# Modulation vectors on the Vector engine: row-dot products with an accumulator output in place of column sums and a TensorE fold, with new weight and condition layouts

A Trainium2 kernel in Tile, reviewed for correctness before it was run.

## The reference

~~~python
import math
import jax, jax.numpy as jnp
from jax import lax
import numpy as np
D_MODEL = 1024
BATCH = 1
SEQ = 128
DEPTH = 4
DEC_BATCH = 1
DEC_SEQ = 256
PAST_LEN = 128
GRID_W = 64
N_MIXERS = 3
N_LRU_LAYERS = (DEPTH + 2) // 3
N_SC_LAYERS = (DEPTH + 1) // 3
N_POOL_LAYERS = DEPTH // 3
D_RNN = D_MODEL
N_LRU_BLOCKS = 16
LRU_BLOCK = D_RNN // N_LRU_BLOCKS
LRU_CONV_W = 4
LRU_PAD_L = 2
LRU_PAD_R = 1
LRU_C = 8.0
SC_CONV_W = 3
POOL_WINDOWS = (2, 4, 8, 16)
N_POOL_GROUPS = 4
POOL_GROUP = D_MODEL // N_POOL_GROUPS
D_FF = 4 * D_MODEL
ALPHA = (2.0 * DEPTH) ** 0.25
BETA = (8.0 * DEPTH) ** -0.25
LN_EPS = 1e-5
kernel_name = 'hybrid_rglru_shortconv_pool_diffusion_step'
def layer_norm(x, g, b):
    xf = x.astype(jnp.float32)
    mu = jnp.mean(xf, axis=-1, keepdims=True)
    var = jnp.mean(jnp.square(xf - mu), axis=-1, keepdims=True)
    y = (xf - mu) * lax.rsqrt(var + LN_EPS)
    return (y * g.astype(jnp.float32) + b.astype(jnp.float32)).astype(x.dtype)
def depthwise_conv(x, w, pad_left, pad_right):
    return lax.conv_general_dilated(
        x, w[:, None, :].astype(x.dtype), window_strides=(1,),
        padding=[(pad_left, pad_right)],
        dimension_numbers=('NWC', 'WIO', 'NWC'),
        feature_group_count=x.shape[-1])
def linear_recurrence(a, u, h0):
    def combine(l, r):
        return l[0] * r[0], r[0] * l[1] + r[1]
    a_cum, u_cum = lax.associative_scan(combine, (a, u), axis=1)
    h = a_cum * h0[:, None, :] + u_cum
    return h, h[:, -1]
def rglru_direction(xc, w_a, b_a, w_x, b_x, lam, h0, reverse):
    bsz, T, _ = xc.shape
    xb = xc.reshape(bsz, T, N_LRU_BLOCKS, LRU_BLOCK)
    r = jax.nn.sigmoid(jnp.einsum('btnd,nde->btne', xb, w_a).reshape(bsz, T, D_RNN) + b_a)
    ig = jax.nn.sigmoid(jnp.einsum('btnd,nde->btne', xb, w_x).reshape(bsz, T, D_RNN) + b_x)
    log_a = (-LRU_C * r.astype(jnp.float32)) * jax.nn.softplus(-lam.astype(jnp.float32))
    a = jnp.exp(log_a)
    u = jnp.sqrt(-jnp.expm1(2.0 * log_a)) * (ig * xc).astype(jnp.float32)
    if reverse:
        a, u = a[:, ::-1], u[:, ::-1]
    h, h_last = linear_recurrence(a, u, h0.astype(jnp.float32))
    if reverse:
        h = h[:, ::-1]
    return h, h_last
def lru_mixer(x, w_in, conv_w, conv_b, w_a, b_a, w_x, b_x, lam, w_out, h0):
    gate, rec = jnp.split(x @ w_in, 2, axis=-1)
    xc = depthwise_conv(rec, conv_w, LRU_PAD_L, LRU_PAD_R) + conv_b
    h_f, s_f = rglru_direction(xc, w_a[0], b_a[0], w_x[0], b_x[0], lam[0], h0[:, 0], False)
    h_b, s_b = rglru_direction(xc, w_a[1], b_a[1], w_x[1], b_x[1], lam[1], h0[:, 1], True)
    y = jax.nn.gelu(gate) * (h_f + h_b).astype(x.dtype)
    return y @ w_out, jnp.stack([s_f, s_b], axis=1).astype(x.dtype)
def short_conv_mixer(x, w_in, conv_w, w_out):
    b_gate, c_gate, v = jnp.split(x @ w_in, 3, axis=-1)
    y = b_gate * depthwise_conv(c_gate * v, conv_w, 1, 1)
    return y @ w_out
def pool_mixer(x, w, scale):
    bsz, T, _ = x.shape
    xf = x.astype(jnp.float32)
    S = jnp.concatenate([jnp.zeros((bsz, 1, D_MODEL), jnp.float32), jnp.cumsum(xf, axis=1)], axis=1)
    t = jnp.arange(T)
    pooled = []
    for g, win in enumerate(POOL_WINDOWS):
        lo = jnp.clip(t - win // 2, 0, T)
        hi = jnp.clip(t + win - win // 2, 0, T)
        Sg = S[..., g * POOL_GROUP:(g + 1) * POOL_GROUP]
        s = jnp.take(Sg, hi, axis=1) - jnp.take(Sg, lo, axis=1)
        cnt = (hi - lo).astype(jnp.float32)
        pooled.append(s / cnt[None, :, None])
    d = (jnp.concatenate(pooled, axis=-1) - xf).astype(x.dtype)
    y = jnp.einsum('btgc,gcd->btgd', d.reshape(bsz, T, N_POOL_GROUPS, POOL_GROUP), w)
    return y.reshape(bsz, T, D_MODEL) * scale
def squared_relu_mlp(x, w1, b1, w2, b2):
    return jnp.square(jax.nn.relu(x @ w1 + b1)) @ w2 + b2
def grid_pos_embed(T):
    rows = T // GRID_W
    row = jnp.broadcast_to(jnp.arange(rows)[:, None], (rows, GRID_W)).reshape(-1).astype(jnp.float32)
    col = jnp.broadcast_to(jnp.arange(GRID_W)[None, :], (rows, GRID_W)).reshape(-1).astype(jnp.float32)
    nf = D_MODEL // 4
    freq = jnp.exp(-math.log(10000.0) * jnp.arange(nf, dtype=jnp.float32) / nf)
    ang_r = row[:, None] * freq
    ang_c = col[:, None] * freq
    return jnp.concatenate([jnp.sin(ang_r), jnp.cos(ang_r), jnp.sin(ang_c), jnp.cos(ang_c)], axis=-1)
def trunk(x, cond, h0_all, p):
    states = []
    for i in range(DEPTH):
        mod = jax.nn.silu(cond) @ p['w_mod'][i] + p['b_mod'][i]
        sh1, sc1, g1, sh2, sc2, g2 = jnp.split(mod[:, None, :], 6, axis=-1)
        h = x * (1 + sc1) + sh1
        kind, j = i % N_MIXERS, i // N_MIXERS
        if kind == 0:
            out, st = lru_mixer(h, p['lru_w_in'][j], p['lru_conv_w'][j], p['lru_conv_b'][j],
                                p['lru_w_a'][j], p['lru_b_a'][j], p['lru_w_x'][j], p['lru_b_x'][j],
                                p['lru_lambda'][j], p['lru_w_out'][j], h0_all[:, j])
            states.append(st)
        elif kind == 1:
            out = short_conv_mixer(h, p['sc_w_in'][j], p['sc_conv_w'][j], p['sc_w_out'][j])
        else:
            out = pool_mixer(h, p['pool_w'][j], p['pool_scale'][j])
        x = layer_norm(ALPHA * x + g1 * out, p['ln_g'][i, 0], p['ln_b'][i, 0])
        h = x * (1 + sc2) + sh2
        f = squared_relu_mlp(h, p['mlp_w1'][i], p['mlp_b1'][i], p['mlp_w2'][i], p['mlp_b2'][i])
        x = layer_norm(ALPHA * x + g2 * f, p['ln_g'][i, 1], p['ln_b'][i, 1])
    return x, jnp.stack(states, axis=1)
def setup_inputs(seed: int = 0) -> dict:
    key = jax.random.key(seed)
    ks = jax.random.split(key, 32)
    f32 = jnp.float32
    def nrm(k, shape, s):
        return jax.random.normal(k, shape, f32) * s
    u = jax.random.uniform(ks[20], (N_LRU_LAYERS, 2, D_RNN), f32, minval=0.9, maxval=0.999)
    sig = u ** (1.0 / LRU_C)
    lam = jnp.log(sig) - jnp.log1p(-sig)
    return {
        'x_prompt': nrm(ks[0], (BATCH, SEQ, D_MODEL), 1.0),
        'x_sample': nrm(ks[1], (DEC_BATCH, DEC_SEQ, D_MODEL), 1.0),
        'state_lru': nrm(ks[2], (DEC_BATCH, N_LRU_LAYERS, 2, D_RNN), 0.5),
        'c': nrm(ks[3], (DEC_BATCH, D_MODEL), 1.0),
        'c_ctx': nrm(ks[4], (D_MODEL,), 1.0),
        'w_mod': nrm(ks[5], (DEPTH, D_MODEL, 6 * D_MODEL), D_MODEL ** -0.5),
        'b_mod': nrm(ks[6], (DEPTH, 6 * D_MODEL), 0.02),
        'ln_g': 1.0 + nrm(ks[7], (DEPTH, 2, D_MODEL), 0.02),
        'ln_b': nrm(ks[8], (DEPTH, 2, D_MODEL), 0.02),
        'mlp_w1': nrm(ks[9], (DEPTH, D_MODEL, D_FF), D_MODEL ** -0.5),
        'mlp_b1': nrm(ks[10], (DEPTH, D_FF), 0.02),
        'mlp_w2': nrm(ks[11], (DEPTH, D_FF, D_MODEL), BETA * D_FF ** -0.5),
        'mlp_b2': nrm(ks[12], (DEPTH, D_MODEL), 0.02),
        'lru_w_in': nrm(ks[13], (N_LRU_LAYERS, D_MODEL, 2 * D_RNN), D_MODEL ** -0.5),
        'lru_conv_w': nrm(ks[14], (N_LRU_LAYERS, LRU_CONV_W, D_RNN), LRU_CONV_W ** -0.5),
        'lru_conv_b': nrm(ks[15], (N_LRU_LAYERS, D_RNN), 0.02),
        'lru_w_a': nrm(ks[16], (N_LRU_LAYERS, 2, N_LRU_BLOCKS, LRU_BLOCK, LRU_BLOCK), LRU_BLOCK ** -0.5),
        'lru_b_a': nrm(ks[17], (N_LRU_LAYERS, 2, D_RNN), 0.02),
        'lru_w_x': nrm(ks[18], (N_LRU_LAYERS, 2, N_LRU_BLOCKS, LRU_BLOCK, LRU_BLOCK), LRU_BLOCK ** -0.5),
        'lru_b_x': nrm(ks[19], (N_LRU_LAYERS, 2, D_RNN), 0.02),
        'lru_lambda': lam,
        'lru_w_out': nrm(ks[21], (N_LRU_LAYERS, D_RNN, D_MODEL), BETA * D_RNN ** -0.5),
        'sc_w_in': nrm(ks[22], (N_SC_LAYERS, D_MODEL, 3 * D_MODEL), D_MODEL ** -0.5),
        'sc_conv_w': nrm(ks[23], (N_SC_LAYERS, SC_CONV_W, D_MODEL), SC_CONV_W ** -0.5),
        'sc_w_out': nrm(ks[24], (N_SC_LAYERS, D_MODEL, D_MODEL), BETA * D_MODEL ** -0.5),
        'pool_w': nrm(ks[25], (N_POOL_LAYERS, N_POOL_GROUPS, POOL_GROUP, POOL_GROUP), BETA * POOL_GROUP ** -0.5),
        'pool_scale': 1.0 + nrm(ks[26], (N_POOL_LAYERS, D_MODEL), 0.1),
    }
def reference(x_prompt, x_sample, state_lru, c, c_ctx, w_mod, b_mod, ln_g, ln_b,
              mlp_w1, mlp_b1, mlp_w2, mlp_b2,
              lru_w_in, lru_conv_w, lru_conv_b, lru_w_a, lru_b_a, lru_w_x, lru_b_x,
              lru_lambda, lru_w_out, sc_w_in, sc_conv_w, sc_w_out, pool_w, pool_scale):
    p = {
        'w_mod': w_mod, 'b_mod': b_mod, 'ln_g': ln_g, 'ln_b': ln_b,
        'mlp_w1': mlp_w1, 'mlp_b1': mlp_b1, 'mlp_w2': mlp_w2, 'mlp_b2': mlp_b2,
        'lru_w_in': lru_w_in, 'lru_conv_w': lru_conv_w, 'lru_conv_b': lru_conv_b,
        'lru_w_a': lru_w_a, 'lru_b_a': lru_b_a, 'lru_w_x': lru_w_x, 'lru_b_x': lru_b_x,
        'lru_lambda': lru_lambda, 'lru_w_out': lru_w_out,
        'sc_w_in': sc_w_in, 'sc_conv_w': sc_conv_w, 'sc_w_out': sc_w_out,
        'pool_w': pool_w, 'pool_scale': pool_scale,
    }
    h0_ctx = jnp.zeros((x_prompt.shape[0], N_LRU_LAYERS, 2, D_RNN), x_prompt.dtype)
    y_prompt, new_state_lru = trunk(x_prompt, c_ctx[None, :], h0_ctx, p)
    xs = x_sample + grid_pos_embed(x_sample.shape[1]).astype(x_sample.dtype)[None]
    y_sample, _ = trunk(xs, c, state_lru, p)
    return (y_prompt, y_sample, new_state_lru)
_drawn_inputs = setup_inputs
def setup_inputs(seed=0):
    import zlib
    import numpy as np
    out = dict(_drawn_inputs(seed))
    spreads = {}
    factors = {'mlp_b1': 4.834, 'mlp_b2': 3.475, 'lru_b_a': 8.0, 'lru_b_x': 8.0, 'pool_scale': 3.84}
    for name, (base, spread) in spreads.items():
        noise = np.random.default_rng([zlib.crc32(name.encode()), seed]).standard_normal(out[name].shape)
        drawn = base * np.exp(spread * noise) if base else spread * noise
        out[name] = __import__('jax').numpy.asarray(drawn.astype(out[name].dtype))
    for name, factor in factors.items():
        out[name] = (out[name] * factor).astype(out[name].dtype)
    return out
~~~

## The kernel before

This version passed the check below.

Parts that the change does not touch are left out, as marked.

~~~python
import heapq
import math
from contextlib import ExitStack, nullcontext
import numpy as np
import concourse.bass as bass
import concourse.tile as tile
from concourse import mybir
from concourse._compat import with_exitstack
F32 = mybir.dt.float32
F32R = mybir.dt.float32r
I32 = mybir.dt.int32
AF = mybir.ActivationFunctionType
ALU = mybir.AluOpType
P = 128
D = 1024
C = D // P
DEPTH = 4
TP = 128
TS = 256
T = TP + TS
DFF = 4 * D
ALPHA = (2.0 * DEPTH) ** 0.25
LN_EPS = 1e-5
GRID_W = 64
WINDOWS = (2, 4, 8, 16)
CONDS = ((0, TP), (TP, T))
LG = 388
LB = 392
LRU_SEG = ((0, TP, 0), (TP + 3, TP + 3 + TS, TP))
HG = 392
SCB = T + 3
PG = T + 8
PBUF = T + 24
BLK = 16
# ... lines 35 to 42 left out
ORD_LIN = [
# ... lines 44 to 46 left out
LIN_HEAD = (6, 4)
LIN_CUTS = ((7, 2, 3, 3, 1), (5, 3, 4, 3, 1))
_early, _late = range(6), (6, 7)
ORD_LOUT = (
# ... lines 51 to 58 left out
SC_M = [m for c in range(8) for m in (8 + c, 16 + c, c)]
ORD_SCIN = ktouter(SC_M[:4], K8) + mouter(SC_M[4:], K8)
ORD_OUT = mouter(range(8), K8)
ORD_POOL = [(2 * g + k, 2 * g + m) for g in range(4) for m in range(2) for k in range(2)]
SH1, SC1, G1, SH2, SC2, G2 = range(6)
ORD_MOD_PE = [
# ... lines 65 to 76 left out
ORD_MOD_DVE = [
# ... lines 78 to 81 left out
MOD_PE = {v: i for i, v in enumerate(ORD_MOD_PE)}
MOD_DVE = {v: i for i, v in enumerate(sum(ORD_MOD_DVE, []))}
PCOLS = {}
_n = 0
for _name, _w in (
    ("cond", C * 2),
    ("bmod0", 32),
    ("pos", 4 * 4 + 4 * GRID_W),
    ("bmod", DEPTH * 6 * 16),
    ("lng", DEPTH * 2 * C * 2),
    ("lnb", DEPTH * 2 * C * 2),
    ("b1", DEPTH * 32),
    ("b2", DEPTH * C * 2),
    ("cw", 2 * C * 4),
    ("cb", 2 * C),
    ("ba", 2 * C * 2),
    ("bx", 2 * C * 2),
    ("lam", 2 * C * 2),
    ("edge", 2 * C * 2 * 3),
    ("h0b", 2 * C),
    ("scw", C * 3),
    ("psc", C * 2),
    ("pedge", 64),
):
    PCOLS[_name] = (_n, _n + _w)
    _n += _w
NPAR = _n
NEARLY = PCOLS["pos"][1]
NSCR = 12 * LB
RAW_BUFS = 4
MARK = 2
W_BUFS = 4
@with_exitstack
def backbone_kernel(ctx, tc, xT, par, wmod0, wmodp, wmodv, w1, w2, lin, lgate, lout, scin, scout, poolw, y_out, st_out):
    nc = tc.nc
    act, vec, gp, pe = nc.scalar, nc.vector, nc.gpsimd, nc.tensor
    const = ctx.enter_context(tc.tile_pool(name="const", bufs=1))
    rawp = ctx.enter_context(tc.tile_pool(name="rawp", bufs=RAW_BUFS))
    wp = ctx.enter_context(tc.tile_pool(name="wp", bufs=W_BUFS))
    hidp = ctx.enter_context(tc.tile_pool(name="hidp", bufs=16))
    hp = ctx.enter_context(tc.tile_pool(name="hp", bufs=1))
    scr = ctx.enter_context(tc.tile_pool(name="scr", bufs=1))
    tmpp = ctx.enter_context(tc.tile_pool(name="tmpp", bufs=9))
    psp = ctx.enter_context(tc.tile_pool(name="psp", bufs=8, space=bass.MemoryType.PSUM))
    uid = [0]
    def nm(s):
        uid[0] += 1
        return f"{s}_{uid[0]}"
    def acc():
        return psp.tile([P, 512], F32, tag="acc", name=nm("acc"))
    def tmp(n=T):
        return tmpp.tile([P, LB], F32, tag="tmp", name=nm("tmp"))[:, :n]
    def cst(n, name, dt=F32):
        return const.tile([P, n], dt, tag=name, name=name)
    items = []
    def X(fn):
        items.append(("x", fn))
    def G(ap, fn):
        items.append(("g", ap, fn))
    def W(ap, tiles):
        raw = ["raw", ap, (len(tiles) + 7) // 8]
        for i in range(0, len(tiles), 8):
            items.append(("w", raw, i // 8, tiles[i : i + 8]))
    def SPLIT(*ks):
        items.append(("s", ks))
    tickno = [0]
    heap = []
    seq = [0]
    def defer(n, fn):
        seq[0] += 1
        heapq.heappush(heap, (tickno[0] + n, seq[0], fn))
# ... lines 153 to 156 left out
    def flush():
        while heap:
            heapq.heappop(heap)[2]()
    def mm3(ps, hi, lo, xs, first, last, lazy=None):
        xhi, xlo = xs
        pe.matmul(ps, lhsT=hi, rhs=xhi, start=first, stop=False)
        pe.matmul(ps, lhsT=lo, rhs=xhi, start=False, stop=False)
        late = lambda: pe.matmul(ps, lhsT=hi, rhs=xlo, start=False, stop=last)
        if lazy is None:
            late()
        else:
            lazy.append(late)
    def linear(blocks, order, rhs, done, kt, wide=0, grp=4, before=None):
        open_ = {}
        lazy, fin = [], []
        def make(i, k, m):
            def f(hi, lo):
                if before:
                    before(i)
                if m not in open_:
                    open_[m] = [acc(), 0]
                ps, cnt = open_[m]
                x = rhs(k, m)
                mm3(ps[:, : x[0].shape[-1]], hi, lo, x, cnt == 0, cnt == kt - 1, lazy if i < wide else None)
                open_[m][1] += 1
                if cnt == kt - 1:
# ... lines 183 to 191 left out
            return f
        for i in range(0, len(order), BLK):
            W(blocks[i // BLK], [make(i + t, k, m) for t, (k, m) in enumerate(order[i : i + BLK])])
    def split_hi_lo(src, hi, lo, on_lo=None):
        act.activation(hi, src, AF.Copy)
        (on_lo or vec).tensor_tensor(lo, src, hi.bitcast(F32), op=ALU.subtract)
    par_e = cst(NEARLY, "par_e")
    par_t = cst(NPAR, "par")
    def pv(name):
        a, b = PCOLS[name]
        return par_t[:, a:b]
    ones_s = cst(P, "ones_s")
    ones_m = cst(P, "ones_m")
    sil = const.tile([P, C, 32], F32, tag="sil", name="sil")
    sth = cst(C * 2, "sth")
    ag = cst(DEPTH * 2 * C * 2, "ag")
    ab = cst(DEPTH * 2 * C * 2, "ab")
    c8h = cst(32, "c8h")
    c8q = cst(32, "c8q")
    bah = cst(32, "bah")
    bxh = cst(32, "bxh")
    st = cst(32, "st")
    warm = cst(1, "warm")
    s1t = cst(T, "s1t")
    s2t = cst(T, "s2t")
    ssb = cst(T, "ssb")
    pick = cst(64, "pick")
    Xt = [cst(T, f"X{c}") for c in range(C)]
    modT = {}
    comb = {}
    def lnv(t, l, j):
        o = (l * 2 + j) * C * 2
        return t[:, o : o + C * 2]
    def col(t, c, k):
        i = 2 * c + k
        return t[:, i : i + 1]
    def lru_col(t, j, c, d):
        i = (j * C + c) * 2 + d
        return t[:, i : i + 1]
    def setup_params():
        nc.sync.dma_start(par_e, par[:, :NEARLY])
        loads(0, 1)
        vec.memset(sil, 0.0)
        cond = par_e[:, : C * 2]
        act.activation(sth, cond, AF.Tanh, scale=0.5)
        vec.tensor_scalar(sth, sth, 1.0, 0.5, op0=ALU.add, op1=ALU.mult)
        vec.tensor_tensor(
            sil[:, :, 0:2],
            sth.rearrange("p (c k) -> p c k", k=2),
            cond.rearrange("p (c k) -> p c k", k=2),
            op=ALU.mult,
        )
        gp.memset(pick, 0.0)
        gp.memset(pick[:, 0:1], 1.0)
        gp.memset(pick[:, 33:34], 1.0)
        gp.memset(ones_s, 1.0 / P)
        gp.memset(ones_m, 1.0 / D)
    def setup_late():
        gp.tensor_scalar(ag, pv("lng"), ALPHA, None, op0=ALU.mult)
        gp.tensor_scalar(ab, pv("lnb"), ALPHA, None, op0=ALU.mult)
        gp.tensor_scalar(bah, pv("ba"), 0.5, None, op0=ALU.mult)
        gp.tensor_scalar(bxh, pv("bx"), 0.5, None, op0=ALU.mult)
        lam = pv("lam")
        t = [cst(32, f"sp{i}") for i in range(6)]
        y, n, r, q, e, s2 = t
        mag = 12582912.0 + 127.0
        stt = vec.scalar_tensor_tensor
        vec.tensor_scalar(y, lam, -1.0, None, op0=ALU.mult)
        vec.tensor_tensor(y, y, lam, op=ALU.max)
        vec.tensor_scalar(y, y, 85.0, -1.0, op0=ALU.min, op1=ALU.mult)
        vec.tensor_scalar(n, y, 1.4426950408889634, mag, op0=ALU.mult, op1=ALU.add)
        vec.tensor_scalar(q, n, -mag, None, op0=ALU.add)
        stt(r, q, -0.693359375, y, op0=ALU.mult, op1=ALU.add)
        stt(r, q, 2.12194440e-4, r, op0=ALU.mult, op1=ALU.add)
        vec.tensor_scalar(q, r, 1.0 / 5040.0, None, op0=ALU.mult)
        for f in (720.0, 120.0, 24.0, 6.0, 2.0, 1.0):
            stt(q, q, 1.0 / f, r, op0=ALU.add, op1=ALU.mult)
        vec.tensor_scalar(e.bitcast(I32), n.bitcast(I32), 23, None, op0=ALU.logical_shift_left)
        stt(e, q, 1.0, e, op0=ALU.add, op1=ALU.mult)
# ... lines 271 to 285 left out
    def gemv(l, v):
        src = wmodp[MOD_PE[l, v]]
        def chunk(k):
            def f(raw):
                if k == 0:
                    gps[0] = acc()
                for i in range(2):
                    for j in range(4):
                        pe.matmul(
                            gps[0][32 * j : 32 * j + 32, :256],
                            lhsT=sil[:, 2 * k + i, :],
                            rhs=raw[:, 1024 * i + 256 * j : 1024 * i + 256 * j + 256],
                            start=(k == 0 and i == 0),
                            stop=(k == 3 and i == 1),
                            tile_position=(0, 32 * j),
                        )
                if k == 3:
                    ps = gps[0]
                    def end():
                        collect(l, v, ps[:, :256], 0)
                        finish(l, v)
                    if in_tail[0]:
                        done_later.append(end)
                    else:
                        end()
            return f
        return [(src[k], chunk(k)) for k in range(4)]
    def collect(l, v, ps, c0):
        if (l, v) not in modT:
            modT[l, v] = const.tile([P, 2 * C], F32, tag=f"m{l % 2}{v}", name=f"m{l}{v}")
        m = modT[l, v]
        n = ps.shape[-1]
        t = tmp(n)
        vec.transpose(t, ps)
        o = PCOLS["bmod"][0] + (l * 6 + v) * 2 * C + 2 * c0
        w = n // 16
        vec.tensor_tensor(
            m[:, 2 * c0 : 2 * c0 + w].rearrange("p (c k) -> p c k", k=2),
            t.rearrange("p (c k) -> p c k", k=32)[:, :, 0:2],
            par_t[:, o : o + w].rearrange("p (c k) -> p c k", k=2),
            op=ALU.add,
        )
    def finish(l, v):
        m = modT[l, v]
        n2 = 2 * C
        def ct(s):
            return const.tile([P, n2], F32, tag=f"{s}{l % 2}", name=f"{s}{l}")
        if v == G1:
            if l == 2:
                g1 = ct("g1")
                gp.tensor_tensor(g1, m, pv("psc"), op=ALU.mult)
                comb["g", 2 * l] = g1
            else:
                comb["g", 2 * l] = m
        elif v == G2:
            xb = ct("xbb")
            comb["g", 2 * l + 1] = m
            o = PCOLS["b2"][0] + l * n2
            gp.tensor_tensor(xb, m, par_t[:, o : o + n2], op=ALU.mult)
            gp.tensor_tensor(xb, xb, lnv(ab, l, 0), op=ALU.add)
            comb["xb", 2 * l + 1] = xb
        else:
            h = v // 3
            sh, one = modT.get((l, 3 * h)), modT.get((l, 3 * h + 1))
            if sh is None or one is None:
                return
            q = l - 1 + h
            sc, gg, bb = ct(f"sc{h}"), ct(f"gg{h}"), ct(f"bb{h}")
            g, b = lnv(pv("lng"), q, 1 - h), lnv(pv("lnb"), q, 1 - h)
            gp.tensor_scalar(sc, one, 1.0, None, op0=ALU.add)
            gp.tensor_tensor(gg, g, sc, op=ALU.mult)
            gp.tensor_tensor(bb, b, sc, op=ALU.mult)
            gp.tensor_tensor(bb, bb, sh, op=ALU.add)
            comb["h", 2 * l + h] = (gg, bb)
    def mac(vecs, first, step):
        t = scr.tile([P, NSCR], F32, tag="scr", name=nm("mac"))
        raw = [t[:, :2048], scr.tile([P, 6 * LB], F32, tag="xs", name=nm("macr"))]
        sums = [[t[:, 2048 + 1024 * i + 512 * k : 2560 + 1024 * i + 512 * k] for k in range(2)] for i in range(2)]
        blocks = [(v, h, b) for v in vecs for h in range(2) for b in range(2)]
        def fetch(i):
            if i < len(blocks):
                v, h, b = blocks[i]
                nc.sync.dma_start(raw[i % 2][:, :2048], wmodv[MOD_DVE[v], h, b])
        def one(i, q, k):
            a = sums[i // 2 % 2][k]
            x = raw[i % 2][:, 512 * q : 512 * q + 512]
            c = 4 * (i % 2) + q
            w = sil[:, c, k : k + 1]
            with tc.issue_after(hcur["end"].ins):
                if c == 0:
                    vec.tensor_scalar(a, x, w, None, op0=ALU.mult)
                else:
                    vec.scalar_tensor_tensor(a, x, w, a, op0=ALU.mult, op1=ALU.add)
        def close(i):
            (l, v), h, _ = blocks[i]
            ps = acc()
            for k in range(2):
                for j in range(4):
                    pe.matmul(
                        ps[32 * j : 32 * j + 32, :P],
                        lhsT=pick[:, 32 * k : 32 * k + 32],
                        rhs=sums[i // 2 % 2][k][:, P * j : P * j + P],
                        start=(k == 0),
                        stop=(k == 1),
                        tile_position=(0, 32 * j),
                    )
            collect(l, v, ps[:, :P], 4 * h)
            if h == 1:
                finish(l, v)
        fetch(0)
        fetch(1)
        at = lambda n: first + int(n * step)
        for i in range(len(blocks)):
            for q in range(4):
                for k in range(2):
                    defer(at(8 * i + 2 * q + k), lambda a=(i, q, k): one(*a))
            defer(at(8 * i + 8) + 2, lambda i=i: fetch(i + 2))
            if i % 2 == 1:
                defer(at(8 * i + 8) + 10, lambda i=i: close(i))
    first_mod = const.tile([P, 32], F32, tag="m00", name="m00")
    first_ps = [None]
    def gemv_first(h):
        def chunk(k):
            def f(raw):
                if k == 0:
                    first_ps[0] = acc()
                for i in range(4):
                    for j in range(4):
                        o = 512 * i + P * j
                        pe.matmul(
                            first_ps[0][32 * j : 32 * j + 32, :P],
                            lhsT=sil[:, 4 * k + i, :],
                            rhs=raw[:, o : o + P],
                            start=(k == 0 and i == 0),
                            stop=(k == 1 and i == 3),
                            tile_position=(0, 32 * j),
                        )
                if k == 1:
                    t = tmp(P)
                    vec.transpose(t, first_ps[0][:, :P])
                    sel = lambda x: x.rearrange("p (s c k) -> p s c k", s=2, k=2)[:, :, 2 * h : 2 * h + 2, :]
                    o = PCOLS["bmod0"][0]
                    vec.tensor_tensor(
                        sel(first_mod),
# ... lines 430 to 432 left out
                    )
                    one = first_mod[:, 16 + 4 * h : 20 + 4 * h]
                    vec.tensor_scalar(one, one, 1.0, None, op0=ALU.add)
            return f
        return [(wmod0[h, k], chunk(k)) for k in range(2)]
    gq = [q for v in ORD_MOD_PE for q in gemv(*v)]
    gpos = [0]
    def GV(n):
        for _ in range(n):
            if gpos[0] < len(gq):
                G(*gq[gpos[0]])
                gpos[0] += 1
    def parking(back):
        fetch, use = park()
        items.insert(len(items) - back, ("x", fetch))
        return use
    def spread(start, n):
        n = min(n, len(gq) - gpos[0])
        body = items[start:]
        del items[start:]
        at = [(i + 1) * len(body) // (n + 1) for i in range(n)]
        for i, it in enumerate(body):
            while at and at[0] <= i:
                at.pop(0)
                GV(1)
            items.append(it)
        GV(len(at))
    hcur = {"first": []}
    def resid(c, ps, g, segs=((0, TP, 0), (TP, T, TP))):
# ... lines 462 to 466 left out
    def ln_evac(idx, segs=((0, TP, 0), (TP, T, TP)), fast=False, late=False):
        sq = {}
        held = []
        s2eng = vec if fast else gp
        def done(c, ps):
            resid(c, ps, comb["g", idx], segs)
            if c == 0:
                defer(5 if late else 3, shift)
            elif 0 in sq:
                stat(c)
            else:
                held.append(c)
        def shift():
            pss = acc()
            pe.matmul(pss[:, :T], lhsT=ones_s, rhs=Xt[0], start=True, stop=True)
            act.activation(ssb, pss[:, :T], AF.Copy)
            for i in range(6 if late else C):
                (vec if fast and i > 2 else gp).tensor_tensor(Xt[i], Xt[i], ssb, op=ALU.subtract)
            if late:
                hcur["late"] = True
                hcur["m"] = acc(), acc()
            sq[0] = True
            stat(0)
# ... lines 490 to 492 left out
        def stat(c):
            sq[c] = tmp()
            act.activation(sq[c], Xt[c], AF.Square)
            if late:
                lag = hcur.get("lag")
                def sums():
                    for m, x in zip(hcur["m"], (Xt[c], sq[c])):
                        pe.matmul(m[:, :T], lhsT=ones_m, rhs=x, start=(c == 0), stop=(c == C - 1))
                hcur["lag"] = sums
                if lag:
                    lag()
# ... lines 504 to 511 left out
            if c == 4:
                act.activation(warm, Xt[4][:, 0:1], AF.Abs_reciprocal_sqrt)
        return done
    tail_ends = set()
    held_splits = []
    def ln_tail(idx, dst, parked=None, ng=2, lazy=False):
        tail_ends.add(id([it for it in items if it[0] == "w"][-1]))
        def stats_a():
            in_tail[0] = True
            if hcur.pop("late", None):
                hcur.pop("lag")()
                return
            m1, m2 = acc(), acc()
            hcur["m"] = (m1, m2)
            pe.matmul(m1[:, :T], lhsT=ones_m, rhs=s1t, start=True, stop=False)
            pe.matmul(m2[:, :T], lhsT=ones_m, rhs=s2t, start=True, stop=False)
            pe.matmul(m1[:, :T], lhsT=ones_m, rhs=Xt[7], start=False, stop=True)
            pe.matmul(m2[:, :T], lhsT=ones_m, rhs=hcur["sq7"], start=False, stop=True)
        X(stats_a)
        if parked:
# ... lines 532 to 537 left out
        def tail():
            m1, m2 = (t[:, :T] for t in hcur["m"])
            msq, v, y0, w, r = tmp(), tmp(), tmp(), tmp(), tmp()
            def cen(c):
                vec.tensor_tensor(Xt[c], Xt[c], m1, op=ALU.subtract)
            act.activation(msq, m1, AF.Square)
            on_pool = 2 if lazy or idx == 2 * DEPTH else C
            if on_pool < C:
                mean = tmp()
                act.activation(mean, m1, AF.Copy)
                for c in range(on_pool, C):
                    gp.tensor_tensor(Xt[c], Xt[c], mean, op=ALU.subtract)
            done_v = vec.scalar_tensor_tensor(v, m2, LN_EPS, msq, op0=ALU.add, op1=ALU.subtract)
            act.activation(y0, v, AF.Abs_reciprocal_sqrt)
            with tc.issue_after(done_v.ins):
                cen(0)
# ... lines 554 to 575 left out
            with tc.issue_after(done_r.ins):
                if not lazy:
                    chunk(0)
                    with ExitStack() as es:
# ... lines 580 to 604 left out
    def h_pair(c, n):
        if c == 0:
            hcur["t"] = hp.tile([P, C * 2 * LB], F32R, tag="h", name=nm("h"))
# ... lines 608 to 618 left out
    def park(n=3):
        todo = gq[gpos[0] : gpos[0] + n]
        gpos[0] += len(todo)
        def fetch():
            if not todo:
                return
            t = hp.tile([P, C * 2 * LB], F32, tag="h", name=nm("park"))
# ... lines 626 to 690 left out
    def hslot(m, n=T):
        t = hidp.tile([P, 2 * LB], F32R, tag="hid", name=nm("hid"))
        hid[m] = (t[:, :n], t[:, n : 2 * n])
        return hid[m]
    def hraw():
        return hidp.tile([P, 2 * LB], F32, tag="hid", name=nm("hidf"))
# ... lines 697 to 715 left out
    def lru(l, j, ng):
        S = {}
        ring = [0]
        def alloc():
            S["y"] = [hslot(c, LG) for c in range(C)]
            t = scr.tile([P, NSCR], F32, tag="scr", name=nm("lru"))
# ... lines 722 to 745 left out
        def gates(g):
            def make(i):
# ... lines 748 to 757 left out
                return f
            def block(raw):
                for i in range(8):
                    make(i)(raw[:, i * P : (i + 1) * P])
# ... lines 762 to 862 left out
        spread(start + LIN_HEAD[j], ng)
        linear([lout[j, i] for i in range(4)], ORD_LOUT, lambda k, m: S["y"][k], ln_evac(2 * l, segs=LRU_SEG, fast=True), 8)
        return parking(6)
    def short_conv(l, ng=0):
        start = len(items)
        S = {}
        def alloc():
# ... lines 870 to 877 left out
        def done(m, ps):
# ... lines 879 to 881 left out
            if kind == 1:
                t = tmp()
                S["c", c] = t
                act.activation(t, ps, AF.Copy)
            elif kind == 2:
                t = S["c", c]
                for a, b, o in ((0, TP, 1), (TP, T, 2)):
                    vec.tensor_tensor(buf[:, a + o : b + o], t[:, a:b], ps[:, a:b], op=ALU.mult)
                w = PCOLS["scw"][0] + c * 3
                n = T + 1
                vec.tensor_scalar(cv[:, :n], buf[:, 0:n], par_t[:, w : w + 1], None, op0=ALU.mult)
                for k in range(1, 3):
                    vec.scalar_tensor_tensor(
                        cv[:, :n], buf[:, k : k + n], par_t[:, w + k : w + k + 1], cv[:, :n], op0=ALU.mult, op1=ALU.add
                    )
            else:
                t = tmp()
                for a, b, o in ((0, TP, 0), (TP, T, 1)):
                    vec.tensor_tensor(t[:, a:b], cv[:, a + o : b + o], ps[:, a:b], op=ALU.mult)
                hi, lo = S["y"][c]
                split_hi_lo(t, hi, lo)
        linear([scin[i] for i in range(12)], ORD_SCIN, hrhs, done, 8, wide=32)
        linear([scout[i] for i in range(4)], ORD_OUT, lambda k, m: S["y"][k], ln_evac(2 * l), 8)
        spread(start, ng)
        return parking(6)
    pool_buf = {}
    pool_t = {}
    def pool_alloc():
        pool_t["one"] = hraw()
        pool_t["cs"] = [hraw() for _ in range(2)]
        pool_t["s"] = [hraw() for _ in range(4)]
        gp.memset(pool_t["one"][:, :PBUF], 1.0)
        for t in pool_t["cs"]:
            gp.memset(t[:, 0:1], 0.0)
# ... lines 916 to 921 left out
    def pool_stage(c):
# ... lines 923 to 929 left out
        elif win == 4:
            n = PBUF - 1
            vec.tensor_tensor(cs[:, 1 : 1 + n], b[:, :n], b[:, 1 : 1 + n], op=ALU.add)
            vec.tensor_tensor(s[:, :PG], cs[:, 1 + o : 1 + o + PG], cs[:, 3 + o : 3 + o + PG], op=ALU.add)
        else:
            vec.tensor_tensor_scan(
                cs[:, 1 : 1 + PBUF], pool_t["one"][:, :PBUF], b, 0.0, op0=ALU.mult, op1=ALU.add
            )
            vec.tensor_tensor(s[:, :PG], cs[:, o + win : o + win + PG], cs[:, o : o + PG], op=ALU.subtract)
        e0 = PCOLS["pedge"][0] + 16 * g
        edge = par_t[:, e0 : e0 + 16].rearrange("p (a b) -> p a b", b=8)
        for at, step in ((0, TP - 8), (TP + 8, TS - 8)):
            v = s[:, at : at + 2 * step].rearrange("p (a b) -> p a b", b=step)[:, :, 0:8]
            vec.tensor_tensor(v, v, edge, op=ALU.mult)
        vec.scalar_tensor_tensor(
# ... lines 945 to 947 left out
    def pool_mix(l):
# ... lines 949 to 961 left out
        linear(
            [poolw],
            ORD_POOL,
            hrhs,
# ... lines 966 to 969 left out
    def first(h):
        p0 = PCOLS["pos"][0]
        view = lambda c: Xt[c][:, TP:].rearrange("p (r w) -> p r w", w=GRID_W)
        shp = [P, TS // GRID_W, GRID_W]
        fin = None
        for c in (2 * h, 2 * h + 1):
            if h < 2:
                e = par_e[:, p0 + 4 * c : p0 + 4 * c + 4].unsqueeze(2)
            else:
                o = p0 + 16 + GRID_W * (c - 4)
                e = par_e[:, o : o + GRID_W].unsqueeze(1)
# ... lines 981 to 990 left out
    def loads(*cs):
        for c in cs:
            nc.sync.dma_start(Xt[c], xT[c])
    X(setup_params)
    use = lru(0, 0, 12)
# ... lines 996 to 1004 left out
    start(0, 0)
    start(0, 1)
    X(lambda: first(0))
    SPLIT(0, 1)
    start(1, 0)
    items.append(early[0])
    start(1, 1)
    X(lambda: first(1))
    SPLIT(2, 3)
    start(2, 0)
    X(lambda: nc.sync.dma_start(par_t, par))
    items.append(early[1])
    start(2, 1)
    X(lambda: first(2))
    X(setup_late)
    items.append(early[2])
    SPLIT(4, 5)
    start(3, 0)
    start(3, 1)
    items.append(early[3])
    X(lambda: first(3))
    items.extend(early[4:])
    items.extend(it for it in body if it not in early)
    ln_tail(1, to_h(1, "mm"), use)
    use = mlp(0, ORD_MOD_DVE[0])
    ln_tail(2, to_h(2, "mm"), use)
    use = short_conv(1)
    ln_tail(3, to_h(3, "mm"), use)
    use = mlp(1, ORD_MOD_DVE[1])
    X(pool_alloc)
    ln_tail(4, to_h(4, "pool"), use, lazy=True)
    pool_mix(2)
    ln_tail(5, to_h(5, "mm"), ng=4)
    use = mlp(2, ORD_MOD_DVE[2])
    ln_tail(6, to_h(6, "lru"), use, ng=1)
    use = lru(3, 1, 0)
    ln_tail(7, to_h(7, "mm"), use, ng=1)
    use = mlp(3)
    ln_tail(8, final_y, use)
    X(lambda: nc.sync.dma_start(st_out, st))
    LEAD = W_BUFS - 1
    halves = [it for it in items if it[0] == "w"]
    index = {id(it): k for k, it in enumerate(halves)}
    auto = 3
    order = []
    def want(k):
        if k < len(halves) and halves[k][2] == 0:
            order.append(halves[k][1])
    for it in items:
# ... lines 1054 to 1060 left out
    def after(name):
        return tc.issue_after(hcur[name].ins) if name in hcur else nullcontext()
    raws = {}
    dptr = [0]
    def issue():
        if dptr[0] < len(order):
            it = order[dptr[0]]
            dptr[0] += 1
            t = rawp.tile([P, BLK * P], F32, tag="raw", name=nm("raw"))
            ap = it[1]
            nc.sync.dma_start(t[:, : ap.shape[-1]], ap)
            raws[id(it)] = t
    wt = {}
    split_done = set()
    def split_a(k):
        _, raw, i, _ = halves[k]
        hi = wp.tile([P, 1024], F32R, tag="whi", name=nm("whi"))
        lo = wp.tile([P, 1024], F32R, tag="wlo", name=nm("wlo"))
        wt[k] = (hi, lo)
        with after("mark_a"):
            act.activation(hi, raws[id(raw)][:, i * 1024 : (i + 1) * 1024], AF.Copy)
    def split_b(k):
        _, raw, i, _ = halves[k]
        hi, lo = wt[k]
        with after("mark_v"):
            vec.tensor_tensor(lo, raws[id(raw)][:, i * 1024 : (i + 1) * 1024], hi.bitcast(F32), op=ALU.subtract)
        split_done.add(k)
        if i + 1 == raw[2]:
            del raws[id(raw)]
            issue()
    started = False
    for it in items:
        if it[0] == "x":
            it[1]()
            if not started:
                for _ in range(RAW_BUFS):
                    issue()
# ... lines 1098 to 1102 left out
        elif it[0] == "s":
            for k in it[1]:
                split_a(k)
                split_b(k)
        else:
            k = index[id(it)]
            if k not in split_done:
                raise RuntimeError("split order")
            if id(it) in tail_ends:
                if k + LEAD < len(halves):
                    held_splits.append(lambda kk=k + LEAD: (split_a(kk), split_b(kk)))
            elif k >= auto and k + LEAD < len(halves):
                defer(2, lambda kk=k + LEAD: split_a(kk))
                defer(4, lambda kk=k + LEAD: split_b(kk))
            hi, lo = wt[k]
            for i, f in enumerate(it[3]):
                s = slice(i * P, (i + 1) * P)
# ... lines 1120 to 1122 left out
def _pack(w, order):
    k, m = w.shape
    t = w.reshape(k // P, P, m // P, P)
    kk = np.array([o[0] for o in order])
    mm = np.array([o[1] for o in order])
    a = t[kk, :, mm, :].reshape(len(order) // BLK, BLK, P, P)
    return np.ascontiguousarray(a.transpose(0, 2, 1, 3).reshape(len(order) // BLK, P, BLK * P))
def _fm(a):
    a = np.asarray(a)
    return np.moveaxis(a.reshape(a.shape[:-1] + (a.shape[-1] // P, P)), -1, 0)
def _dup(a):
    return np.repeat(a[..., None], 2, axis=-1)
def _flat(a):
    return np.ascontiguousarray(a).reshape(P, -1)
def _pos_embed():
    nf = D // 4
    freq = np.exp(np.float32(-math.log(10000.0)) * np.arange(nf, dtype=np.float32) / np.float32(nf))
    out = []
    for n in (TS // GRID_W, GRID_W):
        ang = np.arange(n).astype(np.float32)[:, None] * freq
        e = np.concatenate([np.sin(ang), np.cos(ang)], axis=-1).astype(np.float32)
        out.append(_fm(e).transpose(0, 2, 1).reshape(P, -1))
    return np.concatenate(out, axis=1)
def _pool_edges():
    out = np.ones((4, 2, 8), np.float32)
    for g, w in enumerate(WINDOWS):
# ... lines 1149 to 1151 left out
        out[g, 0], out[g, 1] = f[:8], f[-8:]
    return np.ascontiguousarray(np.broadcast_to(out.reshape(1, -1), (P, 64)))
def _layout(i):
    a = {k: np.asarray(v) for k, v in i.items()}
    f = np.float32
    r = {}
    x = np.concatenate([a["x_prompt"][0], a["x_sample"][0]], axis=0)
    r["xT"] = np.ascontiguousarray(x.T).reshape(C, P, T)
    par = np.zeros((P, NPAR), f)
    def put(name, v):
        s, e = PCOLS[name]
        par[:, s:e] = _flat(v)
    put("cond", np.stack([_fm(a["c_ctx"]), _fm(a["c"][0])], axis=-1))
    put("bmod", _dup(_fm(a["b_mod"])))
    put("bmod0", _dup(_fm(a["b_mod"][0, : 2 * D])))
    put("pos", _pos_embed())
    put("lng", _dup(_fm(a["ln_g"])))
    put("lnb", _dup(_fm(a["ln_b"])))
    put("b1", _fm(a["mlp_b1"]))
    put("b2", _dup(_fm(a["mlp_b2"])))
    put("cw", _fm(a["lru_conv_w"]).transpose(0, 1, 3, 2))
    put("cb", _fm(a["lru_conv_b"]))
    put("ba", _fm(a["lru_b_a"]).transpose(0, 1, 3, 2))
    put("bx", _fm(a["lru_b_x"]).transpose(0, 1, 3, 2))
    put("lam", _fm(a["lru_lambda"]).transpose(0, 1, 3, 2))
    s0 = _fm(a["state_lru"][0])
    edge = np.zeros((P, 2, C, 2, 3), f)
    edge[:, :, :, 0, 2] = s0[:, :, 0, :]
    put("edge", edge)
    put("h0b", s0[:, :, 1, :])
    put("scw", _fm(a["sc_conv_w"][0]).transpose(0, 2, 1))
    put("psc", _dup(_fm(a["pool_scale"][0])))
    put("pedge", _pool_edges())
    r["par"] = par
    wm = a["w_mod"].reshape(DEPTH, C, P, 6, C, 4, 32)
    wp = [wm[l, :, :, s].reshape(4, 2, P, C, 4, 32).transpose(0, 2, 1, 4, 3, 5) for l, s in ORD_MOD_PE]
    r["wmodp"] = np.stack(wp).reshape(len(wp), 4, P, 2048)
    wv = [wm[l, :, :, s].reshape(2, 4, P, 2, 4, 4, 32).transpose(3, 0, 2, 1, 5, 4, 6) for l, s in sum(ORD_MOD_DVE, [])]
    r["wmodv"] = np.stack(wv).reshape(len(wv), 2, 2, P, 2048)
    w0 = wm[0, :, :, :2].reshape(2, 4, P, 2, 4, 2, 4, 32).transpose(4, 0, 2, 1, 6, 3, 5, 7)
    r["wmod0"] = np.ascontiguousarray(w0).reshape(4, 2, P, 2048)
    r["w1"] = np.stack([_pack(w, ORD_W1A + ORD_W1B) for w in a["mlp_w1"]])
    r["w2"] = np.stack([_pack(w, ORD_W2[0] + ORD_W2[1]) for w in a["mlp_w2"]])
    r["lin"] = np.stack([_pack(w, o) for w, o in zip(a["lru_w_in"], ORD_LIN)])
    lg = np.zeros((2, 4, P, 2, 2, 2, P), f)
    for q, name in enumerate(("lru_w_a", "lru_w_x")):
        w = a[name].reshape(2, 2, 4, 2, 2, 64, 64)
        for b in range(2):
            lg[:, :, b * 64 : b * 64 + 64, :, :, q, b * 64 : b * 64 + 64] = w[:, :, :, :, b].transpose(0, 2, 4, 3, 1, 5)
    r["lgate"] = lg.reshape(2, 4, P, 1024)
    r["lout"] = np.stack([_pack(w, ORD_LOUT) for w in a["lru_w_out"]])
    r["scin"] = _pack(a["sc_w_in"][0], ORD_SCIN)
    r["scout"] = _pack(a["sc_w_out"][0], ORD_OUT)
    pw = np.zeros((D, D), f)
    for g in range(4):
        pw[g * 256 : g * 256 + 256, g * 256 : g * 256 + 256] = a["pool_w"][0, g]
    r["poolw"] = _pack(pw, ORD_POOL)[0]
    return r
_INS = ["xT", "par", "wmod0", "wmodp", "wmodv", "w1", "w2", "lin", "lgate", "lout", "scin", "scout", "poolw"]
def _build(arrays):
    import concourse.bacc as _bacc
    nc = _bacc.Bacc("TRN2", target_bir_lowering=False, num_devices=1, dynamic_dma_scratch_size=1024)
    args = [
        nc.dram_tensor(f"in_{n}", arrays[f"in_{n}"].shape, F32, kind="ExternalInput").ap() for n in _INS
    ]
    args.append(nc.dram_tensor("out_y", (C, P, T), F32, kind="ExternalOutput").ap())
    args.append(nc.dram_tensor("out_st", (P, 32), F32, kind="ExternalOutput").ap())
    with tile.TileContext(nc) as tc:
        backbone_kernel(tc, *args)
    return nc
def kernel(**inputs):
    from concourse.bass_utils import run_bass_kernel_spmd as _run
    lay = _layout(inputs)
    arrays = {f"in_{n}": np.ascontiguousarray(lay[n]) for n in _INS}
    nc = _build(arrays)
    r = _run(nc, [arrays], core_ids=[0])
    y = np.asarray(r.results[0]["out_y"]).reshape(D, T).T
    s = np.asarray(r.results[0]["out_st"]).reshape(P, 2, 2, C).transpose(1, 2, 3, 0).reshape(1, 2, 2, D)
    return (
        np.ascontiguousarray(y[:TP])[None],
        np.ascontiguousarray(y[TP:])[None],
        np.ascontiguousarray(s),
    )
~~~

## The change

The part of the modulation GEMV that runs on the Vector engine now keeps output features on partitions and the contraction along the free dimension. Each output column is one `scalar_tensor_tensor` over 1024 elements, with the sum taken by `accum_out` straight into the modulation tile. The `pick` matmuls, their PSUM banks and the transposes drop out, and half as many vector instructions are issued. A broadcast copy of silu(cond), `silb`, is prepared once before the first MLP, and `wmodv` is repacked to match.

~~~diff
--- before.py
+++ after.py
@@ -106,14 +106,14 @@
     PCOLS[_name] = (_n, _n + _w)
     _n += _w
 NPAR = _n
 NEARLY = PCOLS["pos"][1]
-NSCR = 12 * LB
+NSCR = 5 * D
 RAW_BUFS = 4
 MARK = 2
 W_BUFS = 4
 @with_exitstack
-def backbone_kernel(ctx, tc, xT, par, wmod0, wmodp, wmodv, w1, w2, lin, lgate, lout, scin, scout, poolw, y_out, st_out):
+def backbone_kernel(ctx, tc, xT, par, crow, wmod0, wmodp, wmodv, w1, w2, lin, lgate, lout, scin, scout, poolw, y_out, st_out):
     nc = tc.nc
     act, vec, gp, pe = nc.scalar, nc.vector, nc.gpsimd, nc.tensor
     const = ctx.enter_context(tc.tile_pool(name="const", bufs=1))
     rawp = ctx.enter_context(tc.tile_pool(name="rawp", bufs=RAW_BUFS))
@@ -214,9 +214,8 @@
     warm = cst(1, "warm")
     s1t = cst(T, "s1t")
     s2t = cst(T, "s2t")
     ssb = cst(T, "ssb")
-    pick = cst(64, "pick")
     Xt = [cst(T, f"X{c}") for c in range(C)]
     modT = {}
     comb = {}
     def lnv(t, l, j):
@@ -240,11 +239,8 @@
             sth.rearrange("p (c k) -> p c k", k=2),
             cond.rearrange("p (c k) -> p c k", k=2),
             op=ALU.mult,
         )
-        gp.memset(pick, 0.0)
-        gp.memset(pick[:, 0:1], 1.0)
-        gp.memset(pick[:, 33:34], 1.0)
         gp.memset(ones_s, 1.0 / P)
         gp.memset(ones_m, 1.0 / D)
     def setup_late():
         gp.tensor_scalar(ag, pv("lng"), ALPHA, None, op0=ALU.mult)
@@ -356,53 +352,55 @@
             gp.tensor_tensor(gg, g, sc, op=ALU.mult)
             gp.tensor_tensor(bb, b, sc, op=ALU.mult)
             gp.tensor_tensor(bb, bb, sh, op=ALU.add)
             comb["h", 2 * l + h] = (gg, bb)
+    silb = cst(2 * D, "silb")
+    def setup_rows(crow):
+        nc.sync.dma_start(silb, crow)
+        t = scr.tile([P, NSCR], F32, tag="scr", name=nm("sb"))[:, : 2 * D]
+        act.activation(t, silb, AF.Tanh, scale=0.5)
+        vec.tensor_scalar(t, t, 1.0, 0.5, op0=ALU.add, op1=ALU.mult)
+        vec.tensor_tensor(silb, t, silb, op=ALU.mult)
     def mac(vecs, first, step):
         t = scr.tile([P, NSCR], F32, tag="scr", name=nm("mac"))
-        raw = [t[:, :2048], scr.tile([P, 6 * LB], F32, tag="xs", name=nm("macr"))]
-        sums = [[t[:, 2048 + 1024 * i + 512 * k : 2560 + 1024 * i + 512 * k] for k in range(2)] for i in range(2)]
-        blocks = [(v, h, b) for v in vecs for h in range(2) for b in range(2)]
+        raw = [t[:, : 2 * D], t[:, 2 * D : 4 * D]]
+        prod = t[:, 4 * D : 5 * D]
+        blocks = [(v, b) for v in vecs for b in range(4)]
         def fetch(i):
             if i < len(blocks):
-                v, h, b = blocks[i]
-                nc.sync.dma_start(raw[i % 2][:, :2048], wmodv[MOD_DVE[v], h, b])
+                v, b = blocks[i]
+                nc.sync.dma_start(raw[i % 2], wmodv[MOD_DVE[v], b])
         def one(i, q, k):
-            a = sums[i // 2 % 2][k]
-            x = raw[i % 2][:, 512 * q : 512 * q + 512]
-            c = 4 * (i % 2) + q
-            w = sil[:, c, k : k + 1]
+            (l, v), b = blocks[i]
+            if (l, v) not in modT:
+                modT[l, v] = const.tile([P, 2 * C], F32, tag=f"m{l % 2}{v}", name=f"m{l}{v}")
+            o = 2 * (2 * b + q) + k
             with tc.issue_after(hcur["end"].ins):
-                if c == 0:
-                    vec.tensor_scalar(a, x, w, None, op0=ALU.mult)
-                else:
-                    vec.scalar_tensor_tensor(a, x, w, a, op0=ALU.mult, op1=ALU.add)
+                vec.scalar_tensor_tensor(
+                    prod,
+                    raw[i % 2][:, D * q : D * q + D],
+                    1.0,
+                    silb[:, D * k : D * k + D],
+                    op0=ALU.mult,
+                    op1=ALU.mult,
+                    accum_out=modT[l, v][:, o : o + 1],
+                )
         def close(i):
-            (l, v), h, _ = blocks[i]
-            ps = acc()
-            for k in range(2):
-                for j in range(4):
-                    pe.matmul(
-                        ps[32 * j : 32 * j + 32, :P],
-                        lhsT=pick[:, 32 * k : 32 * k + 32],
-                        rhs=sums[i // 2 % 2][k][:, P * j : P * j + P],
-                        start=(k == 0),
-                        stop=(k == 1),
-                        tile_position=(0, 32 * j),
-                    )
-            collect(l, v, ps[:, :P], 4 * h)
-            if h == 1:
-                finish(l, v)
+            l, v = blocks[i][0]
+            m = modT[l, v]
+            o = PCOLS["bmod"][0] + (l * 6 + v) * 2 * C
+            vec.tensor_tensor(m, m, par_t[:, o : o + 2 * C], op=ALU.add)
+            finish(l, v)
         fetch(0)
         fetch(1)
         at = lambda n: first + int(n * step)
         for i in range(len(blocks)):
-            for q in range(4):
+            for q in range(2):
                 for k in range(2):
-                    defer(at(8 * i + 2 * q + k), lambda a=(i, q, k): one(*a))
+                    defer(at(8 * i + 4 * q + 2 * k), lambda a=(i, q, k): one(*a))
             defer(at(8 * i + 8) + 2, lambda i=i: fetch(i + 2))
-            if i % 2 == 1:
-                defer(at(8 * i + 8) + 10, lambda i=i: close(i))
+            if i % 4 == 3:
+                defer(at(8 * i + 8) + 4, lambda i=i: close(i))
     first_mod = const.tile([P, 32], F32, tag="m00", name="m00")
     first_ps = [None]
     def gemv_first(h):
         def chunk(k):
@@ -1025,8 +1023,9 @@
     X(lambda: first(3))
     items.extend(early[4:])
     items.extend(it for it in body if it not in early)
     ln_tail(1, to_h(1, "mm"), use)
+    X(lambda: setup_rows(crow))
     use = mlp(0, ORD_MOD_DVE[0])
     ln_tail(2, to_h(2, "mm"), use)
     use = short_conv(1)
     ln_tail(3, to_h(3, "mm"), use)
@@ -1185,10 +1184,13 @@
     r["par"] = par
     wm = a["w_mod"].reshape(DEPTH, C, P, 6, C, 4, 32)
     wp = [wm[l, :, :, s].reshape(4, 2, P, C, 4, 32).transpose(0, 2, 1, 4, 3, 5) for l, s in ORD_MOD_PE]
     r["wmodp"] = np.stack(wp).reshape(len(wp), 4, P, 2048)
-    wv = [wm[l, :, :, s].reshape(2, 4, P, 2, 4, 4, 32).transpose(3, 0, 2, 1, 5, 4, 6) for l, s in sum(ORD_MOD_DVE, [])]
-    r["wmodv"] = np.stack(wv).reshape(len(wv), 2, 2, P, 2048)
+    wt = a["w_mod"].reshape(DEPTH, D, 6, 4, 2, P)
+    wv = [wt[l, :, s].transpose(1, 3, 2, 0) for l, s in sum(ORD_MOD_DVE, [])]
+    r["wmodv"] = np.stack(wv).reshape(len(wv), 4, P, 2 * D)
+    crow = np.concatenate([a["c_ctx"], a["c"][0]])
+    r["crow"] = np.ascontiguousarray(np.broadcast_to(crow, (P, 2 * D)))
     w0 = wm[0, :, :, :2].reshape(2, 4, P, 2, 4, 2, 4, 32).transpose(4, 0, 2, 1, 6, 3, 5, 7)
     r["wmod0"] = np.ascontiguousarray(w0).reshape(4, 2, P, 2048)
     r["w1"] = np.stack([_pack(w, ORD_W1A + ORD_W1B) for w in a["mlp_w1"]])
     r["w2"] = np.stack([_pack(w, ORD_W2[0] + ORD_W2[1]) for w in a["mlp_w2"]])
@@ -1206,9 +1208,9 @@
     for g in range(4):
         pw[g * 256 : g * 256 + 256, g * 256 : g * 256 + 256] = a["pool_w"][0, g]
     r["poolw"] = _pack(pw, ORD_POOL)[0]
     return r
-_INS = ["xT", "par", "wmod0", "wmodp", "wmodv", "w1", "w2", "lin", "lgate", "lout", "scin", "scout", "poolw"]
+_INS = ["xT", "par", "crow", "wmod0", "wmodp", "wmodv", "w1", "w2", "lin", "lgate", "lout", "scin", "scout", "poolw"]
 def _build(arrays):
     import concourse.bacc as _bacc
     nc = _bacc.Bacc("TRN2", target_bir_lowering=False, num_devices=1, dynamic_dma_scratch_size=1024)
     args = [
~~~

## The check

The check is the build for the chip, then a run in the instruction-level simulator with its race detector on. The run must end, and the outputs must be finite and agree with the reference within bounds. The ways it can end:

A. it passes
B. a data race: two accesses to the same memory (SBUF, PSUM or DRAM) that nothing orders, a PSUM bank conflict among them
C. a semaphore race: a wait that different increments can meet, or an increment or clear that is not ordered with a wait and can change what the wait sees
D. deadlock or hang: instructions wait on each other for ever, whether the build finds the cycle, the simulator stops, or the run times out
E. NaN or inf turns up in an output or on the way
F. wrong values: finite, but they differ from the reference by more than the check allows
G. a read of memory that was never written or still holds another tile's data, or an access out of bounds
H. the build refuses the kernel: no space, an operand or instruction that the hardware rules do not allow, or a check of the builder such as low-precision accumulation
I. the chip stops the program with an error

## The review, before the run

**Layout.** `wt[l, :, s].transpose(1, 3, 2, 0)` gives [b, p, q, d]. So `raw[:, D*q + d]` holds the weight from input d to output 256b + 128q + p. The target column `o = 2 * (2 * b + q) + k` is 2c + k with c = 2b + q, which is what `col` reads. `bmod` starts at (l*6+v)*16 with the same inner order. `crow` is c_ctx then c, matching k = 0 and 1. `_INS` and the kernel signature agree. Safe.

**Numerics.** 0.5(tanh(x/2)+1)x is silu, and the sum is fp32. This relies on `accum_out` being a sum, which is the ordinary use of the operand.

**`raw` and `prod`.** There are two halves of 2·D and one of D, so 5·D = `NSCR`. `fetch(i + 2)` is emitted at `at(8 * i + 8) + 2`. The last product of block i is at `at(8i + 6)`, so the refill follows its readers in program order and Tile orders the two. Safe.

**The `scr` slot.** Its users are the lru tile, then "sb" in `setup_rows`, then "mac". The lru reads feed `lout`, which comes before `ln_tail(1)`. No cycle is visible.

**SBUF.** The visible tiles came to roughly 214 KB per partition before. `silb` adds 8192 bytes and the `scr` tile adds 1664, while the dropped `xs` tile of 6 * LB columns and `pick` take away 9408 and 256, so it stays at about 214 KB. The Trainium skill (SBUF — State Buffer) gives 224 KiB, or 229,376 bytes, and the build keeps 1024 bytes of DMA scratch. It fits, unless omitted lines hold well over 10 KB more.

**`modT` as a completion flag.** This place deserves the least trust. `finish` decides whether a shift/scale pair is ready by `sh, one = modT.get((l, 3 * h)), modT.get((l, 3 * h + 1))` and `if sh is None or one is None: return`.

Formerly the entry appeared in `collect`. The second vector's first `collect` came at `at(48) + 10`, after the first vector's `finish` at `at(32) + 10`. Now `one` creates the entry before its first product.

Take neighbours (1, SH1) and (1, SC1) in one list:
- Blocks 0–3 are SH1 and blocks 4–7 are SC1.
- `one(4, 0, 0)` is deferred to `at(32)`, and it creates `modT[1, SC1]` and writes column 0.
- `close(3)` is deferred to `at(8 * i + 8) + 4` = `at(32) + 4`, so the heap always pops it later.
- With a step near 1, only two or three of the 16 columns exist by then.
- `close(3)` calls `finish(1, SH1)`, which finds both entries.
- It issues `gp.tensor_scalar(sc, one, 1.0, None, op0=ALU.add)` over all 16 columns.

Tile orders that read after the columns already written and before the later ones, so it cannot slip to safety. The remaining columns of `m11` were never written and hold NaN. For layers 2 and 3, slots such as `m04` still hold the tile from two layers earlier, a read the simulator refuses. A second `finish` later recomputes `sc`, `gg` and `bb` correctly, so the outputs alone might survive, but the bad read is executed.

**Are pairs adjacent?** `ORD_MOD_DVE` is omitted, but the visible schedule constrains it. PE chunks are 12 in lru(0), then 5, 5, 5, 5, 4, 4 and 4 over tails 1–7. That is 44 chunks, or 11 vectors, which leaves 11 for the Vector engine. By the start of tail 2 only four PE vectors are complete, and layer 0 needs G1, SH2, SC2 and G2. So (1, SH1) and (1, SC1) almost surely share the first list, most naturally side by side. Either order triggers the read.

**Earlier allocation of the `m` tags.** A clash would need layer l+2's G2 to be computed during mlp(l), which is unlikely.

**PSUM and semaphores.** The change removes PSUM users and adds no manual semaphore.

Whether the first report names an unwritten read or a NaN is the remaining doubt.

Chances: A 7%, B 2%, C 1%, D 4%, E 24%, F 3%, G 51%, H 7%, I 1%.

Forecast: G.

## The result

The version read memory that it had not written, or went out of bounds.

~~~text
RuntimeError: Attempt to read data for sbuf tensor m11_2513 (id: 319) accessed memory that's partially uninitialized
~~~

## The repair

A later version passed the same check. Against the failing version:

~~~diff
--- before.py
+++ after.py
@@ -359,40 +359,41 @@
         t = scr.tile([P, NSCR], F32, tag="scr", name=nm("sb"))[:, : 2 * D]
         act.activation(t, silb, AF.Tanh, scale=0.5)
         vec.tensor_scalar(t, t, 1.0, 0.5, op0=ALU.add, op1=ALU.mult)
         vec.tensor_tensor(silb, t, silb, op=ALU.mult)
     def mac(vecs, first, step):
         t = scr.tile([P, NSCR], F32, tag="scr", name=nm("mac"))
         raw = [t[:, : 2 * D], t[:, 2 * D : 4 * D]]
         prod = t[:, 4 * D : 5 * D]
         blocks = [(v, b) for v in vecs for b in range(4)]
+        rows = {}
         def fetch(i):
             if i < len(blocks):
                 v, b = blocks[i]
                 nc.sync.dma_start(raw[i % 2], wmodv[MOD_DVE[v], b])
         def one(i, q, k):
             (l, v), b = blocks[i]
-            if (l, v) not in modT:
-                modT[l, v] = const.tile([P, 2 * C], F32, tag=f"m{l % 2}{v}", name=f"m{l}{v}")
+            if (l, v) not in rows:
+                rows[l, v] = const.tile([P, 2 * C], F32, tag=f"m{l % 2}{v}", name=f"m{l}{v}")
             o = 2 * (2 * b + q) + k
             with tc.issue_after(hcur["end"].ins):
                 vec.scalar_tensor_tensor(
                     prod,
                     raw[i % 2][:, D * q : D * q + D],
                     1.0,
                     silb[:, D * k : D * k + D],
                     op0=ALU.mult,
                     op1=ALU.mult,
-                    accum_out=modT[l, v][:, o : o + 1],
+                    accum_out=rows[l, v][:, o : o + 1],
                 )
         def close(i):
             l, v = blocks[i][0]
-            m = modT[l, v]
+            m = modT[l, v] = rows[l, v]
             o = PCOLS["bmod"][0] + (l * 6 + v) * 2 * C
             vec.tensor_tensor(m, m, par_t[:, o : o + 2 * C], op=ALU.add)
             finish(l, v)
         fetch(0)
         fetch(1)
         at = lambda n: first + int(n * step)
         for i in range(len(blocks)):
             for q in range(2):
                 for k in range(2):
~~~

## Which parts matter

Each of these was run through the same check:

- only the part of the repair at lines 368 to 368 (from `def fetch(i):`) of the failing version: read memory that it had not written, or went out of bounds, as before

## Why

**The fault.** `finish` uses presence in `modT` as the sign that a vector is complete: `sh, one = modT.get((l, 3 * h)), modT.get((l, 3 * h + 1))`, then `if sh is None or one is None:` and `return`. The change moved the creation of that entry. `one` now runs `modT[l, v] = const.tile(...)` before its first product, and each product fills one of 16 columns through `accum_out=modT[l, v][:, o : o + 1]`. From then until its `close`, an incomplete vector looks ready.

**The order of events.** `m11` is layer 1, `SC1`. It is read as `one` in `gp.tensor_scalar(sc, one, 1.0, None, op0=ALU.add)`. The direct route has SH1 and SC1 of layer 1 next to each other in one list:

- SH1 occupies blocks 4n to 4n+3, and SC1 starts at block 4n+4.
- SC1's first product is deferred to `at(32n+32)`. It creates the `modT` entry and writes column 0.
- SH1's close is deferred to `at(32n+32) + 4`, and the heap pops it later.
- With a step of 1, SC1's first three products fall at offsets 0, 2 and 4. The tie at 4 goes to the close, which was pushed earlier, so two of the 16 columns are written.
- The close calls `finish(1, SH1)`, which finds both entries and reads all 16 columns of `m11`.

Tile orders that read by the order in which it was emitted: after the columns already written and before the later ones. Layer 1 is the first user of the tag `m11`, so the missing columns were never written. That fits "partially uninitialized".

The tile's own close is not the reader at fault. It is deferred to `at(8 * i + 8) + 4`, after the last of the 16 products. With SC1 before SH1, the incomplete tile would have been `m10`.

**Why the old version passed.** There `collect` created the entry. For neighbours in one list, the second vector's first `collect` came at `at(48) + 10`, after the first vector's `finish` at `at(32) + 10`. The old entry also existed while half filled, 8 of 16 columns, but nothing shown read it then.

**The repair.** `one` now collects into the private `rows[l, v]`, and `close` publishes it with `m = modT[l, v] = rows[l, v]`, when all 16 products have been emitted. SH1's `finish` finds no SC1 entry and returns. The one at SC1's close computes the pair once. This cures the fault and does not merely quiet the checker: an incomplete vector can no longer be found in `modT`. The bias add follows the publication but precedes `finish`, with no other emission between.

The line `rows = {}` alone failed as before, as it must, since nothing used it. The effective parts are the redirected creation and `accum_out` in `one`, and the publication in `close`. Neither was run apart from the other. The new layouts, `silb`, `crow` and the `scr` sizing are unchanged by the repair and have no part in the fault.

**Not settled.** `ORD_MOD_DVE`, `first` and `step` are in omitted lines. SH1 might instead have finished on the TensorE path while SC1 was still being summed; `finish` would read the same tile. The repair covers both cases. The message names the tile, not the reading instruction.

## On a chip

By the code, probably little harm: the early `finish` would build `gg` and `bb` partly from leftover SBUF bytes, and SC1's own close calls `finish` again and replaces them in `comb`, so the outputs go wrong only if something uses the first pair before that. This rests on the code alone; no chip run is shown, and the lines that consume `comb["h", ...]` are partly omitted.

## The review in hindsight

The review was right in letter, cause and tile. The deciding step was to ask what presence in `modT` means to `finish`, and then to compare when the entry appears before and after the change: "Now `one` creates the entry before its first product." Setting `at(32)` against `at(32) + 4` turned the suspicion into a definite early read for neighbours in one list, and the order taken as the example, SH1 first, named `m11`.

The adjacency of SH1 and SC1 was inferred from the number of TensorE chunks, since the lists are omitted, and was marked as an inference. The message agrees with SH1 finishing first, but does not prove that both vectors were in the same list. The remark that a later `finish` recomputes the pair correctly, so that the outputs might survive, also stands by the code.

## What to carry to other kernels

When a dictionary entry or handle doubles as a "ready" flag, find every place that tests for it before moving the line that creates it. If a result behind such a flag used to arrive in one or two writes and now arrives a column at a time, check that no test can find the entry while writes are still to be emitted; a private handle, published at the end, is one way. Tile keeps a read and a write of the same bytes in the order in which the code emits them, so a read emitted too early stays ahead of the later writes and sees a half-filled tile.
